# A change to a kernel

A Trainium2 kernel in raw Bass. Each change is traced through the code before it is run; then its result is given, and at the end why.

## The inputs

From the reference program:

~~~python
D_MODEL = 4096
BATCH = 1
SEQ = 256
DEPTH = 1
MLA_HEADS = 16
Q_LORA_RANK = 1024
KV_LORA_RANK = 512
QK_NOPE_DIM = 128
QK_ROPE_DIM = 64
QK_HEAD_DIM = QK_NOPE_DIM + QK_ROPE_DIM
V_HEAD_DIM = 128
MLA_WIDTH = MLA_HEADS * V_HEAD_DIM
ROPE_THETA = 10000.0
Q_BLOCK = 128
DIL_GROUPS = ((128, 1), (512, 4), (2048, 16))
N_DIL_GROUPS = 3
DSWA_HEADS_PER_GROUP = 8
DSWA_HEADS = N_DIL_GROUPS * DSWA_HEADS_PER_GROUP
DSWA_HEAD_DIM = 128
DSWA_QKV_WIDTH = DSWA_HEADS * DSWA_HEAD_DIM
DSWA_WIDTH = DSWA_HEADS_PER_GROUP * DSWA_HEAD_DIM
REL_BUCKETS = 32
REL_MAX_DISTANCE = 1024
DEEPNORM_ALPHA = (2.0 * DEPTH) ** 0.25
DEEPNORM_BETA = (8.0 * DEPTH) ** -0.25
LN_EPS = 1e-5
RMS_EPS = 1e-6
NEG_INF = -1e30
IN_SPLITS = (
    Q_LORA_RANK,
    KV_LORA_RANK + QK_ROPE_DIM,
    DSWA_QKV_WIDTH,
    DSWA_QKV_WIDTH,
    DSWA_QKV_WIDTH,
    MLA_WIDTH,
    DSWA_WIDTH,
    D_MODEL,
    D_MODEL,
)
IN_WIDTH = sum(IN_SPLITS)
DSWA_V_START = IN_OFFSETS[3]
~~~

The reference program's inputs, by name, type and shape:

~~~text
x: float32 [1, 256, 4096]
emb_ln_g: float32 [4096]
emb_ln_b: float32 [4096]
rel_bias: float32 [32, 24]
w_in: float32 [1, 4096, 22080]
q_a_norm_g: float32 [1, 1024]
w_q_b: float32 [1, 1024, 3072]
kv_a_norm_g: float32 [1, 512]
w_kv_b: float32 [1, 512, 4096]
w_o_mla: float32 [1, 2048, 4096]
w_o_dswa: float32 [1, 1024, 4096]
w_out: float32 [1, 4096, 4096]
ln_g: float32 [1, 4096]
ln_b: float32 [1, 4096]
~~~

## The kernel

This version passes the check below. Parts that the changes do not touch are left out, as marked.

~~~python
import numpy as np
from contextlib import ExitStack, contextmanager
import concourse.bass as bass
from concourse import mybir
F32 = mybir.dt.float32
F32R = mybir.dt.float32r
ALU = mybir.AluOpType
ACT = mybir.ActivationFunctionType
AX = mybir.AxisListType
P = 128
D = 4096
SEQ = 256
TT = SEQ // P
Q_RANK, KV_RANK = 1024, 512
# ... lines 15 to 27 left out
COL_DQ = COL_KVA + KV_RANK + ROPE
# ... lines 29 to 34 left out
RES, LEN = TT, P
NDR, NDL = 2 * RES - 1, 2 * LEN - 1
ROWLEN = NDR * NDL
PITCH = 768
CW = 512
RING = 4
XPARTS = D // CW
AHEAD = 3
Z_CUTS = (0, 2, 4, 8, 16, 24, 32)
WARM = 3
KT = D // P
QUAD = CW // HD
UNIT_Q = 2 * QHD
KV_PAIRS, OTHER_PAIRS, GATE_PAIRS = 6, 4, 7
PAIRS = KV_PAIRS + OTHER_PAIRS + GATE_PAIRS
QUADS = KT // 2
BLOCK_COLS = [COL_DK + CW * n for n in range(2 * KV_PAIRS)] + [COL_DQ + 4 * CW, COL_DQ + 5 * CW, COL_GD, COL_GD + CW] \
    + [COL_GM + CW, COL_GM + 2 * CW, COL_GM + 3 * CW, COL_RD + 7 * CW] \
    + [COL_RM + CW * n for n in range(8)] + [COL_RD + CW * n for n in range(1, 7)]
# ... lines 54 to 63 stand in the diff
    return (0, 2)[g] if g < 2 else (g - NQ + 1) % HIS
def hi_user_before(g):
    users = [n for n in range(max(0, g - 2 * HIS), g) if hi_buffer(n) == hi_buffer(g)]
    return users[-1] if users else None
def sevens_before(g):
    return sum(is_seven(n) for n in range(g))
def splits_before(g):
    return g + sevens_before(g)
def pair_loads(p):
    return [(0, 2, BLOCK_COLS[2 * p])] if BLOCK_COLS[2 * p + 1] == BLOCK_COLS[2 * p] + CW else \
        [(i, 1, BLOCK_COLS[2 * p + i]) for i in range(2)]
def quad_arrivals(g):
    return 16 * sum(len(pair_loads(n // QUADS)) for n in range(g % RAWS, g + 1, RAWS))
def first_sums(g):
    return 16 * sum(is_seven(n) for n in range(g % RAWS, g + 1, RAWS))
def gated_pieces(p):
    if p < KV_PAIRS + OTHER_PAIRS - 1:
        return ()
    return (1, 2) if p == KV_PAIRS + OTHER_PAIRS - 1 else (1, 2, 4)
# ... lines 83 to 93 left out
def bucket_table():
# ... lines 95 to 103 left out
    for g, (window, dil) in enumerate(GROUPS):
# ... lines 105 to 111 left out
class Section:
    def __init__(self, name, turns, chunks):
        self.name, self.turns, self.chunks = name, turns, chunks
        self.per_slot, self.per_chunk = sum(c.slots for c in chunks), len(chunks)
def sections():
# ... lines 117 to 121 left out
    half = (KV_RANK + ROPE) // 2
# ... lines 123 to 126 left out
    out = [
        Section("start", None,
                [full(COL_QA, 0, "hT")]
                + [Chunk("in", COL_KVA + half * n, 0, "h", KT // 2, 2, half, s) for n, s in ((0, "qa0"), (1, "kva0"))]
                + [full(COL_QA + CW, 0, "kva1")]),
# ... lines 132 to 144 left out
    for s in out:
        s.slot0, s.chunk0 = slot, chunk
        slot += s.per_slot * (s.turns or 1)
        chunk += s.per_chunk * (s.turns or 1)
        assert s.slot0 % RING == 0 and s.per_slot % RING == 0
        assert s.turns is None or s.per_chunk % 2 == 0
    return out, slot, chunk
SECTIONS, NSLOTS, NCHUNKS = sections()
SEC = {s.name: s for s in SECTIONS}
# ... lines 154 to 162 left out
def slots_of(section):
    n = 0
    for ci, c in enumerate(section.chunks):
        for j in range(c.slots):
            yield c, ci, j, n
            n += 1
class Steps:
    def __init__(self, engine, sem):
        self.engine, self.sem, self.n, self.i, self.per = engine, sem, 0, None, 0
    def enter(self, i, per):
        self.i, self.per, self.base = i, per, self.n
    def leave(self, turns_):
        if self.i is not None:
            assert self.n - self.base == self.per, (self.sem, self.n - self.base)
            self.n = self.base + self.per * turns_
            self.i = None
    def done(self, ins):
        ins.then_inc(self.sem, 1)
        self.n += 1
    def wait(self):
# ... lines 183 to 189 stand in the diff
ROWS = ROWS_LO + 3
def z_piece_of(k):
    return [n for n, end in enumerate(Z_CUTS[1:]) if k < end][0]
def bias_dmas(head):
    return TT if head < QUAD else 1
def bias_arrivals(head):
    return 16 * sum(bias_dmas(n) for n in range(head + 1) if n % 2 == head % 2)
def program(nc, x, emb_g, emb_b, rel_bias, w_in, qa_g, w_qb, kva_g, w_kvb, w_om, w_od, w_out, ln_g, ln_b, out):
    ident_c = nc.inline_tensor(np.eye(P, dtype=np.float32), name="identity_const").ap()
    rope_c = nc.inline_tensor(rope_table(), name="rope_const").ap()
    bucket_c = nc.inline_tensor(bucket_table(), name="bucket_const").ap()
    group_c = nc.inline_tensor(np.repeat(np.eye(NG, dtype=np.float32), GH, axis=1), name="group_const").ap()
# ... lines 202 to 207 stand in the diff
        base = (nc.sbuf_base + 31) // 32 * 32
# ... lines 209 to 218 stand in the diff
        oper_lo = sb("oper_lo", OPER + 32 * K, [P, KT, SEQ], F32R)
        w_raw = sb("w_raw", RINGS, [P, RING, 2 * CW])
        w_hi = sb("w_hi", RINGS + 16 * K, [P, RING, 2 * CW], F32R)
        w_lo = sb("w_lo", RINGS + 32 * K, [P, RING, 2 * CW], F32R)
        x_sb = sb("x_sb", R_A, [P, TT, D])
        am_hi = sb("am_hi", R_A, [P, MLA_HEADS, SEQ], F32R)
        am_lo = sb("am_lo", R_A + 16 * K, [P, MLA_HEADS, SEQ], F32R)
        resid = sb("resid", R_A, [P, TT, D])
        bucket_sb = sb("bucket_sb", R_B, [BUCKETS + NG, ROWLEN])
# ... lines 228 to 242 stand in the diff
        b_hi = sb("b_hi", R_B, [P, GH, SEQ], F32R)
        b_lo = sb("b_lo", R_B + 8 * K, [P, GH, SEQ], F32R)
        ln_g_row = sb("ln_g_row", R_B, [P, D])
        h_val = sb("h_val", R_C, [P, 4, SEQ])
        gm_sb = sb("gm_sb", R_C, [P, TT, MLA_W])
# ... lines 248 to 253 stand in the diff
        v_sb = sb("v_sb", R_C + 27 * K, [P, TT, 2, HD])
        qn_hi = sb("qn_hi", R_C + 29 * K, [P, 2, SEQ], F32R)
        a_sb = sb("a_sb", R_C, [P, TT, CW])
        dv_sb = sb("dv_sb", R_C + 4 * K, [P, TT, CW])
        dqT = sb("dqT", R_C + 8 * K, [P, QUAD, SEQ])
        dkT = sb("dkT", R_C + 12 * K, [P, QUAD, SEQ])
        o_sb = sb("o_sb", R_C + 16 * K, [P, NG, TT, QUAD, HD])
        gate_sb = sb("gate_sb", R_C + 28 * K, [P, TT, CW])
        dk_sb = sb("dk_sb", R_C + 28 * K, [P, TT, CW])
        ln_raw = sb("ln_raw", R_C, [ROWS, D])
        ln_rows_sb = sb("ln_rows_sb", R_C + 16 * K, [ROWS, D], F32R)
        o = SMALL
        ident = sb("ident", o, [P, P])
        rope_sb = sb("rope_sb", o + 512, [P, 2, TT, ROPE])
        kpeT = sb("kpeT", o + 1536, [P, SEQ], F32R)
        NV = 2 * KT + Q_RANK // P + KV_RANK // P
        gains = sb("gains", o + 2560, [P, NV])
        stat = sb("stat", o + 2880, [P, 16])
        pair = sb("pair", o + 3264, [P, TT, 2])
# ... lines 273 to 280 left out
        kva_sb = sb("kva_sb", TAIL + 1024, [P, TT, KV_RANK + ROPE])
# ... lines 282 to 293 left out
        qrope = sb("qrope", R_C + 31 * K, [P, TT, 2, ROPE])
# ... lines 295 to 298 left out
        stage = [sb(f"stage{n}", R_B + (4 + 8 * n) * K, [P, TT, CW]) for n in range(2)]
# ... lines 300 to 306 left out
        acc = [ctx.enter_context(nc.psum_tensor(f"acc{n}", [P, TT, CW], F32)) for n in range(2)]
        BK = [ctx.enter_context(nc.psum_tensor(f"bank{n}", [P, CW], F32)) for n in range(4)]
        bA, bB, bC, bD = BK
        def sem(name):
            return ctx.enter_context(nc.semaphore(name))
        w_loaded = [sem(f"w_loaded{n}") for n in range(RING)]
        w_hi_ready, w_lo_ready, slot_done, acc_free = (sem(n) for n in ("w_hi_ready", "w_lo_ready", "slot_done", "acc_free"))
        x_loaded = [sem(f"x_loaded{n}") for n in range(XPARTS)]
        consts_loaded, bias_in = sem("consts_loaded"), sem("bias_in")
        vector_step, pool_step, sqrt_ready, var_ready = (sem(n) for n in ("vector_step", "pool_step", "sqrt_ready", "var_ready"))
        gains_ps, gains_ready = sem("gains_ps"), sem("gains_ready")
        z_ready, hT_ps, hT_hi, hT_val, hT_lo = (sem(n) for n in ("z_ready", "hT_ps", "hT_hi", "hT_val", "hT_lo"))
        rows_ps, rows_ready, rows_ready2, rows_stored = (sem(n) for n in ("rows_ps", "rows_ready", "rows_ready2", "rows_stored"))
        sumsq_ready, normed, nT_ps, nT_hi, nT_val, nT_lo = (sem(n) for n in ("sumsq_ready", "normed", "nT_ps", "nT_hi", "nT_val", "nT_lo"))
        kpe_roped, kpe_ps, kpe_hi_ready, kpe_lo_ready = (sem(n) for n in ("kpe_roped", "kpe_ps", "kpe_hi_ready", "kpe_lo_ready"))
        gate_sig, gm_loaded, gm_gated = sem("gate_sig"), sem("gm_loaded"), sem("gm_gated")
        (q_evac, q_roped, qnT_ps, qpT_ps, knT_ps, qn_hi_ready, qp_hi_ready, kn_hi_ready, qk_lo_ready, scores, negmax, probs_ready,
         probsT_ps, probsT0, probsT1, o_ps, gated_ready, gT_ps, am_hi_ready, am_lo_ready) = (
            sem(n) for n in ("q_evac", "q_roped", "qnT_ps", "qpT_ps", "knT_ps", "qn_hi_ready", "qp_hi_ready", "kn_hi_ready",
                             "qk_lo_ready", "scores", "negmax", "probs_ready", "probsT_ps", "probsT0", "probsT1", "o_ps",
                             "gated_ready", "gT_ps", "am_hi_ready", "am_lo_ready"))
        (dT_ps, dTA_ready, dTB_ready, dscores, dnegmax, dprobs_ready, dprobsT_ps, dprobsT_ready, do_ps, do_ready,
         mdiff_ready, mexp_ready, mix_ready, bT_ps, b_hi_ready, b_lo_ready) = (
            sem(n) for n in ("dT_ps", "dTA_ready", "dTB_ready", "dscores", "dnegmax", "dprobs_ready", "dprobsT_ps",
                             "dprobsT_ready", "do_ps", "do_ready", "mdiff_ready", "mexp_ready", "mix_ready", "bT_ps",
                             "b_hi_ready", "b_lo_ready"))
        dk_loaded, dv_loaded, dq_loaded, gd_loaded, ym_stored = (
            sem(n) for n in ("dk_loaded", "dv_loaded", "dq_loaded", "gd_loaded", "ym_stored"))
        sig_m_loaded, ym_loaded = ([sem(f"{name}{n}") for n in range(2)] for name in ("sig_m_loaded", "ym_loaded"))
        bias_loaded = [sem(f"bias_loaded{n}") for n in range(2)]
        (r_sig, merged, mT_ps, m_hi, m_lo, h_done, ln_zeroed, ln_raw_loaded, ln_hi, ln_lo,
         last_ps, last_taken, shift_ready, shift_ps, shift_rows_ready, offsets_ps, y_done, stored) = (
            sem(n) for n in ("r_sig", "merged", "mT_ps", "m_hi", "m_lo", "h_done",
# ... lines 340 to 346 stand in the diff
            sem(n) for n in ("t_step", "t_made", "t_hi_ready", "t_lo_ready", "sum_step", "sums_ready", "q_hi_ready", "q_lo_ready",
                             "quad_done", "p1_out", "u_done", "c_done", "c_gated", "blocks_stored", "fourth_stored", "raw_free",
                             "sig_d_loaded"))
        emb_loaded, x_again, ln_g_loaded = ([sem(f"{name}{n}") for n in range(2)] for name in ("emb_loaded", "x_again", "ln_g_loaded"))
        x_rows = x[0].rearrange("(p t) d -> p t d", t=TT)
        out_rows = out[0].rearrange("(p t) d -> p t d", t=TT)
        weights = {"in": w_in[0], "qb": w_qb[0], "kvb": w_kvb[0], "om": w_om[0], "od": w_od[0], "out": w_out[0]}
        left = {"h": (oper_hi, oper_lo), "qa": (qa_hi, qa_lo), "kva": (kva_hi, kva_lo), "am": (am_hi, am_lo),
                "b": (b_hi, b_lo)}
        block = ctx.enter_context(nc.Block())
        def tok(t):
            return slice(t * P, (t + 1) * P)
        def offsets(t, n):
            return (acc[0][:, 0, :], acc[0][:, 1, :], bA[:, :], bB[:, :], bC[:, :], acc[1][:, 0, :], acc[1][:, 1, :])[(t * LAST_BLOCKS + n) % 7]
        def store(engine, t, first, n):
            cols = slice(first * CW, (first + n) * CW)
            engine.wait_ge(y_done, t * LAST_BLOCKS + first + n)
            engine.dma_start(out_rows[:, t, cols], resid[:, t, cols]).then_inc(stored, 16)
        side_banks = [b[:, :] for b in BK]
        acc_banks = [acc[n][:, t, :] for n in range(2) for t in range(TT)]
# ... lines 367 to 370 left out
        def slot_index(section, i, n):
            return at(i, section.per_slot, section.slot0 + n)
        def chunk_index(section, i, ci):
            return at(i, section.per_chunk, section.chunk0 + ci)
        def wait_slot_done(engine, section, i, n):
            engine.wait_ge(slot_done, at(i, section.per_slot, section.slot0 + n + 1))
        def wait_before_rewrite(engine, semaphore, section, i, n):
            if i is not None or section.slot0 + n >= RING:
                engine.wait_ge(semaphore, at(i, section.per_slot, section.slot0 + n - RING + 1))
        def merge_block(i, c):
            return 7 if c.side == "yd_last" else int(c.side[2:])
        def merged_tiles(i, c, j):
            return slice(4 * merge_block(i, c) + 2 * (j - 2), 4 * merge_block(i, c) + 2 * (j - 1))
        def chunk_ahead(si, n):
            s = SECTIONS[si]
            if n < s.per_slot:
                return [c for c, ci, j, m in slots_of(s) if m == n][0]
            if si + 1 == len(SECTIONS) or s.name == "start":
                return None
            c = SECTIONS[si + 1].chunks[0]
            assert s.turns is None or (c.kt, c.width) == (s.chunks[0].kt, s.chunks[0].width)
            return c
        @block.sync
        def _(sp):
            for n in range(XPARTS):
                cols = slice(n * D // XPARTS, (n + 1) * D // XPARTS)
                sp.dma_start(x_sb[:, :, cols], x_rows[:, :, cols]).then_inc(x_loaded[n], 16)
            sp.wait_ge(x_loaded[XPARTS - 4], 16)
            def quad_loads():
                for g in range(NQ):
# ... lines 401 to 410 stand in the diff
                        sp.wait_ge(raw_free, g - RAWS - (g - RAWS) // QUADS)
                    for i, n, col in pair_loads(p):
                        rows = w_in[0][2 * q * P:(2 * q + 2) * P, col:col + n * CW]
                        sp.dma_start(q_raw[g % RAWS].rearrange("p (a i) n -> p a (i n)", a=2)[:, :, i * CW:(i + n) * CW],
                                     rows.rearrange("(a p) n -> p a n", p=P)).then_inc(q_loaded[g % RAWS], 16)
                sp.wait_ge(quad_done, NQ - 2)
            for s in SECTIONS:
                if s.name == "gates":
                    quad_loads()
                with turns(nc, sp, s) as i:
                    first = [c.col if i is None else sp.snap(i * c.per + c.col) for c in s.chunks]
                    bare = [m for c, _, j, m in slots_of(s) if i is not None and j == 0 and c.col == 0]
                    for c, ci, j, n in slots_of(s):
                        if n not in bare:
                            wait_before_rewrite(sp, w_lo_ready, s, i, n + 1 if n + 1 in bare else n)
                        if s.name == "gates" and n == 3:
                            sp.wait_ge(quad_done, NQ - 1)
                        rows = weights[c.w][j * c.kt * P:(j + 1) * c.kt * P]
                        cols = rows[:, bass.ds(first[ci], c.width)]
                        ring = w_raw[:, n % RING, 0:c.kt * c.width].rearrange("p (a n) -> p a n", a=c.kt)
                        sp.dma_start(ring, cols.rearrange("(a p) n -> p a n", p=P)).then_inc(w_loaded[n % RING], 16)
            for piece in LAST_STORES[0::2]:
                store(sp, *piece)
            sp.wait_ge(stored, 16 * len(LAST_STORES))
        @block.tensor
        def _(pe):
            def product(s, i, c, ci, j, n):
                if j == 0 and (i is not None or s.chunk0 + ci >= 2):
                    pe.wait_ge(acc_free, at(i, s.per_chunk, s.chunk0 + ci - 1))
                pe.wait_ge(w_lo_ready, at(i, s.per_slot, s.slot0 + n + 1))
                hi, lo = left[c.left]
                result = acc[(s.chunk0 + ci) % 2]
# ... lines 443 to 452 left out
                ins.then_inc(slot_done, 1)
# ... lines 454 to 457 left out
            def direct_quad(p, q):
                g = p * QUADS + q
                raw_lo, hi = q_low[g % RAWS], q_hi[hi_buffer(g)]
                banks = direct_banks(p)
                pe.wait_ge(q_lo_ready, splits_before(g + 1))
                if q:
# ... lines 464 to 466 left out
                    ins.then_inc(raw_free, 1)
                    for i, t, a in parts:
                        y, k = banks[2 * i + t], 2 * q + a
                        pe.matmul(y, oper_hi[:, k, tok(t)], hi[:, 2 * a + i, :], start=False, stop=False)
                        ins = pe.matmul(y, oper_lo[:, k, tok(t)], hi[:, 2 * a + i, :], start=False, stop=q == QUADS - 1 and a == 1)
# ... lines 472 to 485 left out
            def seven_quad(p, q):
                g, n = p * QUADS + q, SEVEN.index(q)
                raw_lo, hi = q_low[g % RAWS], q_hi[hi_buffer(g)]
                sum_lo = q_sum_low[sevens_before(g) % 2]
                first, last = n == 0, n == len(SEVEN) - 1
                p2, p3, p4, x = direct_banks(p)
                p1, p6, p7, p5 = mixed_banks(p)
                if p == 0 and first:
                    pe.wait_ge(acc_free, 4)
                    pe.wait_ge(t_lo_ready, len(SEVEN))
# ... lines 496 to 499 left out
                four = ((p1, oper_hi[:, k1, tok(0)], oper_lo[:, k1, tok(0)]), (p5, t_hi[:, n, 0, :], t_lo[:, n, 0, :]),
                        (p2, oper_hi[:, k2, tok(0)], oper_lo[:, k2, tok(0)]), (p4, t_hi[:, n, 3, :], t_lo[:, n, 3, :]))
                for m, (y, b_hi_, b_lo_) in enumerate(four):
                    ins = pe.matmul(y, b_hi_, raw_lo[:, m, :], start=m < 2 and first, stop=False)
                ins.then_inc(raw_free, 1)
                for m, (y, b_hi_, b_lo_) in enumerate(four):
# ... lines 506 to 508 left out
                three(p6, t_hi[:, n, 2, :], t_lo[:, n, 2, :], hi[:, 4, :], sum_lo[:, 0, :], first, last)
                three(p7, t_hi[:, n, 1, :], t_lo[:, n, 1, :], hi[:, 5, :], sum_lo[:, 1, :], first, last)
                three(p3, oper_hi[:, k2, tok(1)], oper_lo[:, k2, tok(1)], hi[:, 6, :], sum_lo[:, 2, :], False, False).then_inc(quad_done, 1)
            def column_pairs():
                pe.wait_ge(nT_val, KV_RANK // P)
                pe.wait_ge(kpe_lo_ready, 1)
                for p in range(PAIRS):
                    for q in range(QUADS):
                        if q in SEVEN:
# ... lines 518 to 522 left out
            def last_slots(s, j0):
                for t in range(TT):
                    for j in range(j0, KT // 2):
                        if t == 0:
                            pe.wait_ge(w_lo_ready, s.slot0 + j + 1)
                        for a in range(2):
                            k, y = 2 * j + a, acc[1][:, t, :]
# ... lines 530 to 545 left out
            def first_product(j, c):
# ... lines 547 to 552 left out
                for a in range(2):
                    for t in range(TT):
                        y, k = acc[0][:, t, :], 2 * j + a
# ... lines 556 to 560 left out
                for a in range(2):
                    for t in range(TT):
                        y, k = acc[0][:, t, :], 2 * j + a
                        ins = pe.matmul(y, oper_lo[:, k, tok(t)], wh[a], start=False, stop=k == KT - 1)
                ins.then_inc(slot_done, 1)
# ... lines 566 to 582 left out
            def mla_side(step, unit1, head1, chunks):
                if step == 1:
                    pe.wait_ge(q_roped, unit1)
                    pe.wait_ge(acc_free, chunks)
# ... lines 587 to 630 left out
            def heads_T(g, i, free):
                pe.wait_ge(acc_free, free)
# ... lines 633 to 635 left out
                for n, (src, bank) in enumerate(((dk_sb, bA), (dk_sb, bB), (a_sb, bC), (a_sb, bD))):
# ... lines 637 to 675 left out
            def side(s, i, c, ci, j):
                if c.side == "qa0" and j == 2:
                    bias_rows()
                elif c.side == "kva1":
# ... lines 680 to 685 left out
                    if j == 8:
                        pe.wait_ge(kpe_roped, 1)
                        for t in range(TT):
                            ins = pe.transpose(bC[0:ROPE, tok(t)], kva_sb[:, t, KV_RANK:KV_RANK + ROPE], ident)
                        ins.then_inc(kpe_ps, 1)
                elif c.side == "qa1":
# ... lines 692 to 694 left out
                    if 6 <= j < 10:
                        norm_pair(qa_sb, j - 6, j - 4)
                elif c.side == "gm0" and j == 0:
                    pe.wait_ge(kpe_lo_ready, 1)
                elif c.side in ("mla", "mla_kv", "mla_last"):
                    step = j + 4 if c.side == "mla_kv" else j
                    unit = i if i is not None else MLA_HEADS // 2 - (1 if c.side == "mla_last" else 2)
                    mla_side(step, unit + 1, unit * 2 + 1, unit * 2 + SEC["mla"].chunk0)
# ... lines 703 to 716 left out
                        for t in range(TT):
                            f = 2 * (j - 2) + hh
                            ins = pe.transpose(BK[j - 2][:, hh * SEQ + t * P:hh * SEQ + (t + 1) * P],
                                               ym[merge_block(i, c) % 2][:, t, f * P:(f + 1) * P], ident)
                    ins.then_inc(mT_ps, 1)
            pe.wait_ge(consts_loaded, 80)
            pe.transpose(bD[:, 0:NV], vecs[:, :], ident[0:NV, 0:NV]).then_inc(gains_ps, 1)
            pe.wait_ge(x_loaded[XPARTS - 2], 16)
            for n in range(WARM):
                pe.matmul(bC[:, :], ident[:, :], ident.rearrange("p (a n) -> p a n", a=1).broadcast_to([P, CW // P, P]), start=True, stop=True)
            for s in SECTIONS:
                if s.name == "gates":
                    column_pairs()
                with turns(nc, pe, s) as i:
                    for c, ci, j, n in slots_of(s):
                        if c.side == "hT":
                            if j == 1:
                                pe.wait_ge(gains_ready, 1)
                            first_product(j, c)
# ... lines 736 to 741 stand in the diff
                            pe.wait_ge(b_lo_ready, GH // 2)
                        if s.name == "out0":
                            pe.wait_ge(m_lo, j + 1)
                        if s is SECTIONS[-1] and j >= c.slots - RING:
                            if j == c.slots - RING:
                                last_slots(s, j)
                            continue
                        product(s, i, c, ci, j, n)
                        side(s, i, c, ci, j)
            def shift_to_rows(t):
                pe.wait_ge(shift_ready, t + 1)
                pe.transpose(bD[0:ROWS, tok(t)], shift_cols[:, t, 0:ROWS], ident).then_inc(shift_ps, 1)
            def offset_block(t, n):
                e = t * LAST_BLOCKS + n
                if e == 0:
                    pe.wait_ge(ln_lo, 4)
                pe.wait_ge(shift_rows_ready, t + 1)
                if e in (5, 6):
                    pe.wait_ge(last_taken, e - 4)
# ... lines 761 to 772 left out
        def _(act):
# ... lines 774 to 778 left out
            def split_hi(s, i, c, n):
                act.wait_ge(w_loaded[n % RING], at(i, s.per_slot // RING * 16, ((s.slot0 + n) // RING + 1) * 16))
                wait_before_rewrite(act, slot_done, s, i, n)
# ... lines 782 to 800 left out
            def t_high(n):
                act.wait_ge(t_made, n + 1)
                act.activation(t_hi[:, n, :, :], t_val[:, :, :], ACT.Copy).then_inc(t_hi_ready, 1)
            def quad_high(g):
                r, h = g % RAWS, hi_buffer(g)
                if hi_user_before(g) is not None:
                    act.wait_ge(quad_done, hi_user_before(g) + 1)
                elif g:
                    act.wait_ge(w_lo_ready, SEC["start"].per_slot)
                    act.wait_ge(slot_done, SEC["start"].per_slot - 1)
                if is_seven(g):
# ... lines 812 to 814 left out
                act.activation(q_hi[h][:, 0:4, :], q_raw[r][:, :, :], ACT.Copy).then_inc(q_hi_ready, 1)
                if is_seven(g):
                    act.wait_ge(sums_ready, sevens_before(g) + 1)
                    act.activation(q_hi[h][:, 4:7, :], q_sum[sevens_before(g) % 2][:, :, :], ACT.Copy).then_inc(q_hi_ready, 1)
            def first_product_out(p):
                act.wait_ge(quad_done, p * QUADS + QUADS - 1)
# ... lines 821 to 824 left out
            def gate_pair(p):
                for n in gated_pieces(p):
                    c = {1: c_sb[3], 2: c_sb[2], 4: c_first[:, :, :]}[n]
                    act.wait_ge(c_done, 4 * p + n)
                    act.activation(c, c, ACT.Sigmoid).then_inc(c_gated, 1)
            def column_pairs():
                for g in range(NQ):
                    p, q = g // QUADS, g % QUADS
# ... lines 833 to 838 left out
                act.wait_ge(quad_done, NQ - 1)
                for n in range(AHEAD):
                    split_hi(SEC["gates"], None, SEC["gates"].chunks[0], n)
                gate_pair(PAIRS - 1)
            def norm_val(gain0, b, event):
                act.wait_ge(nT_ps, event + 1)
                for a in range(2):
                    k = 2 * b + a
                    if event >= 2:
                        act.wait_ge(nT_lo, 2 * event + a - 3)
# ... lines 849 to 875 left out
            def att(g, i, j):
                kw = SEQ if g == 0 else P
                if j == 2:
                    for n, (dst, bank) in enumerate(((dkT, bA), (dqT, bC))):
# ... lines 880 to 894 left out
            def side(s, i, c, ci, j, n):
                if (c.side, j) in T_STEPS:
                    t_high(T_STEPS.index((c.side, j)))
# ... lines 898 to 900 left out
                elif c.side == "qa0" and j == 2:
# ... lines 902 to 904 left out
                elif c.side == "kva1":
                    if j == 1:
                        act.wait_ge(acc_free, 3)
                        sums_of_squares(kva_sb, KV_RANK, 0)
# ... lines 909 to 915 left out
                elif c.side == "qa1":
                    if j == 1:
                        act.wait_ge(qa_loaded, 16)
                        sums_of_squares(qa_sb, Q_RANK, 1)
# ... lines 920 to 927 left out
                elif c.side == "gm0" and j == 0:
                    wait_slot_done(act, s, i, n - 1)
                    act.activation(gm_sb[:, :, 0:CW], acc[(s.chunk0 + ci - 1) % 2][:, :, :], ACT.Sigmoid).then_inc(gate_sig, 1)
# ... lines 931 to 950 left out
                elif c.side == "rd0" and j == 0:
                    wait_slot_done(act, s, i, n - 1)
                    act.activation(sig_d, acc[(s.chunk0 + ci - 1) % 2][:, :, :], ACT.Sigmoid).then_inc(r_sig, 1)
# ... lines 954 to 976 left out
            for si, s in enumerate(SECTIONS):
# ... lines 978 to 994 left out
        def _(dve):
            steps = Steps(dve, vector_step)
            def split_lo(s, i, c, n):
                dve.wait_ge(w_hi_ready, at(i, s.per_slot, s.slot0 + n + 1))
                wait_before_rewrite(dve, slot_done, s, i, n)
# ... lines 1000 to 1027 left out
            def evacuate(s, i, n, pieces):
# ... lines 1029 to 1031 left out
                ins.then_inc(acc_free, 1)
            def t_values(n):
                k = 2 * SEVEN[n]
# ... lines 1035 to 1037 left out
                dve.tensor_tensor(h_pair[:, :, :], oper_hi[:, k:k + 2, :].bitcast(F32), oper_lo[:, k:k + 2, :].bitcast(F32),
                                  ALU.add).then_inc(t_step, 1)
                b11, b12, b21, b22 = (h_pair[:, a, tok(t)] for a in range(2) for t in range(TT))
                t1, t3, t2, t4 = (t_val[:, m, :] for m in range(4))
# ... lines 1042 to 1049 left out
            def t_low(n):
                dve.wait_ge(t_hi_ready, n + 1)
                dve.tensor_tensor(t_lo[:, n, :, :], t_val[:, :, :], t_hi[:, n, :, :].bitcast(F32), ALU.subtract).then_inc(t_lo_ready, 1)
            def quad_sums(g):
                r, m = g % RAWS, sevens_before(g)
                raw, out_ = q_raw[r], q_sum[m % 2]
                dve.wait_ge(s1_made[r], first_sums(g))
                if m >= 2:
                    before = [n for n in range(g) if is_seven(n)][-2]
# ... lines 1059 to 1063 left out
            def quad_low(g):
                r, h = g % RAWS, hi_buffer(g)
                dve.wait_ge(q_hi_ready, splits_before(g) + 1)
                if is_seven(g):
                    dve.wait_ge(sums_ready, sevens_before(g) + 1)
                dve.tensor_tensor(q_low[r], q_raw[r], q_hi[h][:, 0:4, :].bitcast(F32), ALU.subtract).then_inc(q_lo_ready, 1)
                if is_seven(g):
# ... lines 1071 to 1073 left out
            def mixed_out(p):
                p1, p6, p7, p5 = mixed_banks(p)
                c0, c1, c2, c3 = c_sb
                dve.wait_ge(p1_out, p + 1)
                dve.tensor_tensor(c1, c0, p6, ALU.add).then_inc(u_done, 1)
                dve.wait_ge(u_done, 4 * p + 1)
                dve.tensor_tensor(c2, c1, p7, ALU.add).then_inc(u_done, 1)
                dve.wait_ge(u_done, 4 * p + 2)
                dve.tensor_tensor(c1, c1, p5, ALU.add).then_inc(u_done, 1)
                dve.tensor_tensor(c3, c2, p5, ALU.add).then_inc(u_done, 1)
            def direct_out(p):
                p2, p3, p4, x = direct_banks(p)
                c0, c1, c2, c3 = c_sb
                dve.wait_ge(quad_done, (p + 1) * QUADS)
                dve.wait_ge(u_done, 4 * (p + 1))
                dve.tensor_tensor(c3, x, c3, ALU.add).then_inc(c_done, 1)
                dve.tensor_tensor(c2, p4, c2, ALU.add).then_inc(c_done, 1)
                dve.tensor_tensor(c0, p2, c0, ALU.add).then_inc(c_done, 1)
                dve.tensor_tensor(c1, p3, c1, ALU.add).then_inc(c_done, 1)
# ... lines 1093 to 1111 stand in the diff
                direct_out(PAIRS - 1)
                split_lo(SEC["gates"], None, SEC["gates"].chunks[0], 2)
            def scale_latent(src, width, event, part):
                if part == 0:
                    dve.wait_ge(sumsq_ready, TT * event)
                    dve.tensor_scalar(stat[:, 0:2], stat[:, 4:6], 1.0 / width, RMS_EPS, ALU.mult, ALU.add).then_inc(var_ready, 1)
                elif part == 1:
                    after_root(event + 1)
                else:
                    for t in range(TT):
                        ins = dve.tensor_scalar(src[:, t, 0:width], src[:, t, 0:width], stat[:, 6 + t:7 + t], None, ALU.mult)
                    ins.then_inc(normed, 1)
            def norm_split(hi, lo, b, event):
                for a in range(2):
                    k, v = 2 * b + a, n_val[:, (2 * event + a) % 4, :]
                    dve.wait_ge(nT_val, 2 * event + a + 1)
                    dve.tensor_copy(hi[:, k, :], v).then_inc(nT_hi, 1)
                    dve.wait_ge(nT_hi, 2 * event + a + 1)
                    dve.tensor_tensor(lo[:, k, :], v, hi[:, k, :].bitcast(F32), ALU.subtract).then_inc(nT_lo, 1)
            def silu(dst, src, sigmoids):
                dve.wait_ge(gate_sig, sigmoids)
                dve.tensor_tensor(dst, dst, src, ALU.mult).then_inc(acc_free, 1)
# ... lines 1134 to 1171 left out
            def evacuate_q(s, i, n):
                wait_slot_done(dve, s, i, n - 1)
                a = acc[SEC["unit0"].chunk0 % 2][:, :, 0:UNIT_Q].rearrange("p t (h d) -> p t h d", h=2)
                unit1 = at(i, 1, {"unit0": 1, "mla": 2, "mla7": 8}[s.name])
                dve.tensor_copy(q_nope, a[:, :, :, 0:NOPE])
                dve.tensor_copy(q_rope, a[:, :, :, NOPE:QHD]).then_inc(acc_free, 1)
            def evacuate_kv(s, i, n):
                wait_slot_done(dve, s, i, n - 1)
                a = acc[(SEC["unit0"].chunk0 + 1) % 2][:, :, :].rearrange("p t (h x d) -> p t h x d", h=2, x=2)
# ... lines 1181 to 1183 left out
                ins.then_inc(acc_free, 1)
            def att(g, s, i, j):
                kw = SEQ if g == 0 else P
                if j == 2:
                    for n, (dst, bank) in enumerate(((dkT, bB), (dqT, bD))):
# ... lines 1189 to 1216 left out
            def side(s, i, c, ci, j, n):
                prev = acc[(s.chunk0 + ci - 1) % 2]
                free1 = chunk_index(s, i, ci)
                if (c.side, j) in T_STEPS:
                    t_values(T_STEPS.index((c.side, j)))
                if (c.side, j - 1) in T_STEPS:
                    t_low(T_STEPS.index((c.side, j - 1)))
# ... lines 1224 to 1228 left out
                elif c.side == "kva0":
                    half = (KV_RANK + ROPE) // 2
                    if j == 0:
                        evacuate(s, i, n, [(kva_sb[:, :, 0:half], prev[:, :, 0:half])])
                elif c.side == "kva1":
                    half = (KV_RANK + ROPE) // 2
                    if j == 0:
                        evacuate(s, i, n, [(kva_sb[:, :, half:2 * half], prev[:, :, 0:half])])
                    if j in (3, 4, 5):
                        scale_latent(kva_sb, KV_RANK, 1, j - 3)
                    if j in (6, 7):
                        norm_split(kva_hi, kva_lo, j - 6, j - 6)
# ... lines 1241 to 1244 left out
                elif c.side == "qa0":
                    if j == 0:
                        evacuate(s, i, n, [(qa_sb[:, :, 0:CW], prev[:, :, :])])
# ... lines 1248 to 1251 left out
                elif c.side == "qa1":
                    if j in (3, 4, 5):
                        scale_latent(qa_sb, Q_RANK, 2, j - 3)
# ... lines 1255 to 1291 left out
                elif c.side == "rd0" and j == 0:
                    dve.wait_ge(r_sig, 1)
                    dve.sem_inc(acc_free, 1)
                elif c.side[:2] == "yd":
                    if j == 0:
# ... lines 1297 to 1301 left out
                        dve.tensor_tensor(sig_d, prev[:, :, :], sig_d, ALU.mult).then_inc(acc_free, 1)
                        dve.wait_ge(ym_loaded[block % 2], 16 * (block // 2 + 1))
                        dve.wait_ge(acc_free, free1)
# ... lines 1305 to 1343 left out
            def residual(s, i, n, block0, prev):
                dve.wait_ge(slot_done, at(i, s.per_slot, s.slot0 + n))
                blocks = SEC["out"].per_chunk
# ... lines 1347 to 1349 left out
                dve.scalar_tensor_tensor(out=y, in0=y, scalar=ALPHA, in1=prev[:, :, :], op0=ALU.mult,
                                         op1=ALU.add).then_inc(acc_free, 1)
                dve.wait_ge(acc_free, at(i, blocks, SEC["out0"].chunk0 + block0 + 1))
# ... lines 1353 to 1361 left out
            def gated_out(s, i, n, m, prev):
                wait_slot_done(dve, s, i, n - 1)
                dve.wait_ge(sig_m_loaded[m % 2], at(i, 32, 16 * (m // 2 + 1)))
                dve.tensor_tensor(stage[m % 2], prev[:, :, :], stage[m % 2], ALU.mult).then_inc(acc_free, 1)
# ... lines 1366 to 1433 left out
            for si, s in enumerate(SECTIONS):
# ... lines 1435 to 1444 left out
            def last_stats(t):
# ... lines 1446 to 1450 left out
                dve.scalar_tensor_tensor(out=y, in0=y, scalar=ALPHA, in1=acc[1][:, t, :], op0=ALU.mult,
# ... lines 1452 to 1499 left out
        def _(pool):
# ... lines 1501 to 1525 left out
                    off = ROWLEN - 1 - ((n - t) * NDL + 2 * (LEN - 1))
                    src = bass.AP(tensor=bias_rows_d.tensor, offset=first + off, ap=[[1, P], [NDL, n], [1, P]])
                    pool.dma_start(dst, src).then_inc(bias_loaded[b], 16)
            pool.wait_ge(rows_ready, 1)
            pool.wait_ge(rows_ready2, 1)
            pool.wait_ge(bias_in, 64)
            pool.dma_start(bias_rows_d[:, 0:ROWLEN], rowsb[:, 0:ROWLEN]).then_inc(rows_stored, 16)
            pool.wait_ge(normed, 1)
            rotate(kva_sb[:, :, KV_RANK:KV_RANK + ROPE], ropet, kpe_roped, None)
            def first_sum(g):
                raw = q_raw[g % RAWS]
                pool.wait_ge(q_loaded[g % RAWS], quad_arrivals(g))
                p, q = g // QUADS, g % QUADS
                below = w_in[0][(2 * q + 1) * P:(2 * q + 2) * P, BLOCK_COLS[2 * p + 1]:BLOCK_COLS[2 * p + 1] + CW]
                pool.dma_start(raw[:, 1, :], below, accum_op=ALU.add).then_inc(s1_made[g % RAWS], 16)
            def store_pair(p):
                dst = blocks_d[2 * p:2 * p + 2].rearrange("i p t n -> p i t n")
                for n, (piece, c) in enumerate(((dst[:, 1, 1, :], c_sb[3]), (dst[:, 1, 0, :], c_sb[2]), (dst[:, 0, :, :], c_first[:, :, :]))):
                    if (1, 2, 4)[n] in gated_pieces(p):
                        pool.wait_ge(c_gated, gated_before(p) + n + 1)
# ... lines 1546 to 1562 stand in the diff
            pool.wait_ge(quad_done, NQ)
            for k in range(3):
                pool.dma_start(gm_sb[:, :, (k + 1) * CW:(k + 2) * CW], blocks_d[GM_BLOCK + k]).then_inc(gm_loaded, 16)
            pool.wait_ge(rows_stored, 16)
            shape = [P, TT, 2, ROPE]
            for n, (turns_, chunks0) in enumerate(((None, SEC["unit0"].chunk0 + 1), (6, SEC["mla"].chunk0 + 1), (None, SEC["mla7"].chunk0 + 1))):
                def one(i):
                    pool.wait_ge(acc_free, at(i, 2, chunks0))
                    rotate(q_rope, qrope, q_roped, shape)
                if turns_ is None:
                    one(None)
                else:
                    with pool.Fori(0, turns_) as i:
                        steps.enter(i, POOL_STEPS["mla"])
                        one(i)
                    steps.leave(turns_)
            pool.wait_ge(am_lo_ready, MLA_HEADS // 2)
            def load_sig_m(n):
                if n < D // CW:
                    pool.dma_start(stage[n % 2][:, :, :], blocks_d[RM_BLOCK + n]).then_inc(sig_m_loaded[n % 2], 16)
            def store_gated(n):
                pool.wait_ge(acc_free, SEC["dswa"].chunk0 + SEC["dswa"].per_chunk * (n // 4) + n % 4 + 2)
# ... lines 1585 to 1590 left out
            for u, (quad, g) in enumerate(units):
# ... lines 1592 to 1627 left out
            first = SEC["out0"].slot0
# ... lines 1629 to 1632 left out
            for n in range(D // CW):
                cols = slice(n * CW, (n + 1) * CW)
                pool.wait_ge(slot_done, first + (KT // 2) * n)
# ... lines 1636 to 1638 left out
                for row, vec in enumerate((emb_g, emb_b)):
                    pool.dma_start(emb_rows[n % 2][:, row, :], vec[cols].rearrange("(a n) -> a n", a=1).broadcast_to([P, CW])
                                   ).then_inc(emb_loaded[n % 2], 16)
                pool.wait_ge(slot_done, first + (KT // 2) * n + 3)
                pool.dma_start(ln_g_row[:, cols], ln_g[0:1, cols].broadcast_to([P, CW])).then_inc(ln_g_loaded[n % 2], 16)
                if n == 2:
                    pool.wait_ge(ln_zeroed, 1)
                    for at_ in (0, ROWS_LO):
                        pool.dma_start(ln_raw[at_:at_ + 2, :], ln_g[0:1, :].broadcast_to([2, D])).then_inc(ln_raw_loaded, 16)
                        pool.dma_start(ln_raw[at_ + 2:at_ + 3, :], ln_b[0:1, :]).then_inc(ln_raw_loaded, 16)
def kernel(x, emb_ln_g, emb_ln_b, rel_bias, w_in, q_a_norm_g, w_q_b, kv_a_norm_g, w_kv_b, w_o_mla, w_o_dswa, w_out,
# ... lines 1650 to 1657 left out
    for name, value in given.items():
        a = np.ascontiguousarray(value)
        arrays[f"in_{name}"] = a
        args.append(nc.dram_tensor(f"in_{name}", a.shape, mybir.dt.from_np(a.dtype), kind="ExternalInput").ap())
    out = nc.dram_tensor("out_h", (1, SEQ, D), F32, kind="ExternalOutput").ap()
    program(nc, *args, out)
    return run(nc, [arrays], core_ids=[0]).results[0]["out_h"]
~~~

## The check

Each version is built for the chip and then run in the instruction-level simulator with its race detector on. The run must end, and the outputs must be finite and agree with the reference within bounds. A version can fail by a data race, a semaphore race, a deadlock, NaN or inf, wrong values, a read of memory that it has not written, or a refusal by the build. The simulator fills memory that was never written with NaN and refuses most reads of bytes that still belong to an earlier tile.

## Change 1, to the kernel above

~~~diff
--- before.py
+++ after.py
@@ -54,10 +54,10 @@
 K_BLOCK, V_BLOCK, DQ_BLOCK, GD_BLOCK, GM_BLOCK, RM_BLOCK = 0, KV_PAIRS, 2 * KV_PAIRS, 2 * KV_PAIRS + 2, 2 * KV_PAIRS + 4, 2 * KV_PAIRS + 8
 RD_BLOCKS = [None] + [RM_BLOCK + 7 + n for n in range(1, 7)] + [GM_BLOCK + 3]
 QUADS = KT // 2
-SEVEN = (2, 4, 5, 7, 9, 11, 13, 14)
+SEVEN = (2, 4, 5, 7, 8, 10, 11, 13, 14)
 NQ = PAIRS * QUADS
 RAWS, HIS = 6, 3
-QA_RAW = RAWS - 1
+KVA_RAW, QA_RAW = 2, RAWS - 1
 def is_seven(g):
     return g % QUADS in SEVEN
 def hi_buffer(g):
@@ -183,7 +183,7 @@
         self.engine.wait_ge(self.sem, at(self.i, self.per, self.n))
 VECTOR_STEPS = {"mla": 3, "dswa": 37, "out": 8}
 POOL_STEPS = {"mla": 2}
-T_STEPS = (("qa0", 5), ("qa0", 8), ("qa0", 11), ("qa0", 14), ("kva0", 4), ("kva0", 8), ("kva0", 12), ("kva1", 12))
+T_STEPS = (("qa0", 5), ("qa0", 8), ("qa0", 11), ("qa0", 14), ("kva0", 3), ("kva0", 6), ("kva0", 9), ("kva0", 12), ("kva1", 12))
 LAST_BLOCKS = D // CW
 LAST_STORES = tuple((t, first, n) for t in range(TT) for first, n in ((0, 1), (1, 2), (3, 2), (5, 2), (7, 1)))
 ROWS_LO = 32
@@ -202,6 +202,7 @@
     blocks_d = nc.dram_tensor("pair_blocks", (2 * PAIRS, P, TT, CW), F32).ap()
     gated_mla_d = nc.dram_tensor("gated_mla", (D // CW, P, TT, CW), F32).ap()
     qa_d = nc.dram_tensor("latent_queries", (P, TT, Q_RANK), F32).ap()
+    kva_d = nc.dram_tensor("latent_keys", (P, 2, KV_RANK // P, SEQ), F32).ap()
     bias_rows_d = nc.dram_tensor("bias_rows", (NG * GH, PITCH), F32).ap()
     with ExitStack() as ctx:
         K = 1024
@@ -209,10 +210,9 @@
         OPER = base
         RINGS = OPER + 64 * K
         R_A = RINGS + 48 * K
-        R_B = R_A + 36 * K
+        R_B = R_A + 40 * K
         R_C = R_B + 16 * K
-        R_D = R_C + 32 * K
-        SMALL = R_D + 8 * K
+        SMALL = R_C + 32 * K
         def sb(name, at_, shape, dt=F32):
             return nc.alloc_sbuf_tensor_at(name, shape, dt, offset=at_).ap()
         oper_hi = sb("oper_hi", OPER, [P, KT, SEQ], F32R)
@@ -228,15 +228,15 @@
         rowsb = sb("rowsb", R_B + 4 * K, [NG * GH, PITCH])
         relb = sb("relb", R_B + 8 * K, [BUCKETS + NG, NG * GH])
         t_hi = sb("t_hi", R_A, [P, len(SEVEN), 4, P], F32R)
-        t_lo = sb("t_lo", R_A + 16 * K, [P, len(SEVEN), 4, P], F32R)
-        h_pair = sb("h_pair", R_A + 32 * K, [P, 2, SEQ])
-        t_val = sb("t_val", R_A + 34 * K, [P, 4, P])
-        q_raw = [sb(f"q_raw{n}", at_, [P, 4, CW]) for n, at_ in enumerate((R_B, R_B + 8 * K, RINGS + 32 * K, RINGS + 40 * K, R_D, R_C + 24 * K))]
-        q_low = [sb(f"q_low{n}", at_, [P, 4, CW], F32R) for n, at_ in enumerate((R_B, R_B + 8 * K, RINGS + 32 * K, RINGS + 40 * K, R_D, R_C + 24 * K))]
+        t_lo = sb("t_lo", R_A + 2 * len(SEVEN) * K, [P, len(SEVEN), 4, P], F32R)
+        h_pair = sb("h_pair", R_A + 4 * len(SEVEN) * K, [P, 2, SEQ])
+        t_val = sb("t_val", R_A + (4 * len(SEVEN) + 2) * K, [P, 4, P])
+        q_raw = [sb(f"q_raw{n}", at_, [P, 4, CW]) for n, at_ in enumerate((R_B, R_B + 8 * K, R_C + 16 * K, RINGS + 32 * K, RINGS + 40 * K, R_C + 24 * K))]
+        q_low = [sb(f"q_low{n}", at_, [P, 4, CW], F32R) for n, at_ in enumerate((R_B, R_B + 8 * K, R_C + 16 * K, RINGS + 32 * K, RINGS + 40 * K, R_C + 24 * K))]
         q_hi = [sb(f"q_hi{n}", at_, [P, 7, CW], F32R) for n, at_ in enumerate((R_C, RINGS, RINGS + 14 * K))]
         q_sum = [sb(f"q_sum{n}", SMALL + 3328 + n * 6 * K, [P, 3, CW]) for n in range(2)]
         q_sum_low = [sb(f"q_sum_low{n}", SMALL + 3328 + n * 6 * K, [P, 3, CW], F32R) for n in range(2)]
-        c_first = sb("c_first", R_A + 32 * K, [P, 2, CW])
+        c_first = sb("c_first", R_A + 4 * len(SEVEN) * K, [P, 2, CW])
         c_sb = [c_first[:, 0, :], c_first[:, 1, :], sb("c_third", R_C + 14 * K, [P, CW]), sb("c_fourth", RINGS + 28 * K, [P, CW])]
         qa_hi = sb("qa_hi", R_B, [P, Q_RANK // P, SEQ], F32R)
         qa_lo = sb("qa_lo", R_B + 8 * K, [P, Q_RANK // P, SEQ], F32R)
@@ -248,6 +248,7 @@
         gm_sig = sb("gm_sig", R_A, [P, 3, TT, CW])
         kva_hi = sb("kva_hi", R_C + 16 * K, [P, KV_RANK // P, SEQ], F32R)
         kva_lo = sb("kva_lo", R_C + 20 * K, [P, KV_RANK // P, SEQ], F32R)
+        kva_both = sb("kva_both", R_C + 16 * K, [P, 2, KV_RANK // P, SEQ])
         qa_sb = sb("qa_sb", R_C + 24 * K, [P, TT, Q_RANK])
         q_nope = sb("q_nope", R_C + 24 * K, [P, TT, 2, NOPE])
         q_rope = sb("q_rope", R_C + 26 * K, [P, TT, 2, ROPE])
@@ -340,7 +341,7 @@
                              "ln_zeroed", "ln_raw_loaded", "ln_hi", "ln_lo", "last_ps", "last_taken", "shift_ready", "shift_ps",
                              "shift_rows_ready", "offsets_ps", "y_done", "stored"))
         q_loaded = [sem(f"q_loaded{n}") for n in range(RAWS)]
-        qa_stored, qa_loaded = sem("qa_stored"), sem("qa_loaded")
+        qa_stored, qa_loaded, kva_stored, kva_loaded = (sem(n) for n in ("qa_stored", "qa_loaded", "kva_stored", "kva_loaded"))
         s1_made = [sem(f"s1_made{n}") for n in range(RAWS)]
         (t_step, t_made, t_hi_ready, t_lo_ready, sum_step, sums_ready, q_hi_ready, q_lo_ready, quad_done, p1_out, u_done, c_done,
          c_gated, blocks_stored, fourth_stored, raw_free, sig_d_loaded) = (
@@ -401,10 +402,12 @@
                     p, q = g // QUADS, g % QUADS
                     if g == 0:
                         sp.wait_ge(rows_stored, 16)
-                    elif g in (2, 3):
-                        sp.wait_ge(slot_done, SEC["start"].per_slot - (2 if g == 2 else 0))
+                    elif g == KVA_RAW:
+                        sp.wait_ge(kva_stored, 16)
+                    elif g in (3, 4):
+                        sp.wait_ge(slot_done, SEC["start"].per_slot - (2 if g == 3 else 0))
                     elif g == QA_RAW:
-                        sp.wait_ge(qa_stored, 16)
+                        sp.wait_ge(qa_stored, 32)
                     elif g >= RAWS and (g - RAWS) % QUADS == 0:
                         sp.wait_ge(quad_done, g - RAWS + 1)
                     elif g >= RAWS:
@@ -736,6 +739,7 @@
                             continue
                         if s.name == "unit0" and j == 0:
                             pe.wait_ge(nT_lo, (Q_RANK + KV_RANK) // P)
+                            pe.wait_ge(kva_loaded, 16)
                         if c.left == "am" and j == 0:
                             pe.wait_ge(am_lo_ready, MLA_HEADS // 2)
                         if c.left == "b" and j == 0:
@@ -1093,19 +1097,19 @@
             def column_pairs():
                 for g in range(NQ):
                     p, q = g // QUADS, g % QUADS
-                    sums_late = p > 0 and q == SEVEN[0] + 1
+                    sums_late = q == SEVEN[0] + 1 if p else q == 1
                     if g + 1 < NQ and is_seven(g + 1) and not sums_late:
                         quad_sums(g + 1)
                     if p and q == 2:
                         direct_out(p - 1)
                     quad_low(g)
-                    if sums_late:
+                    if g == 1:
+                        dve.wait_ge(slot_done, SEC["start"].per_slot)
+                        dve.tensor_copy(qa_sb[:, :, CW:2 * CW], acc[1][:, :, :]).then_inc(acc_free, 1)
+                    if sums_late and is_seven(g + 1):
                         quad_sums(g + 1)
                     if p and q == 0:
                         mixed_out(p - 1)
-                    if g == 1:
-                        dve.wait_ge(slot_done, SEC["start"].per_slot)
-                        dve.tensor_copy(qa_sb[:, :, CW:2 * CW], acc[1][:, :, :]).then_inc(acc_free, 1)
                 mixed_out(PAIRS - 1)
                 for n in range(2):
                     split_lo(SEC["gates"], None, SEC["gates"].chunks[0], n)
@@ -1546,17 +1550,25 @@
                     else:
                         pool.wait_ge(c_done, 4 * p + (1, 2, 4)[n])
                     pool.dma_start(piece, c).then_inc(blocks_stored if n else fourth_stored, 16)
+            pool.wait_ge(acc_free, 1)
+            pool.dma_start(qa_d[:, :, 0:CW], qa_sb[:, :, 0:CW]).then_inc(qa_stored, 16)
+            pool.wait_ge(nT_lo, KV_RANK // P)
+            pool.dma_start(kva_d[:, :, :, :], kva_both[:, :, :, :]).then_inc(kva_stored, 16)
             for g in range(NQ):
                 if is_seven(g):
                     first_sum(g)
                 if g == SEVEN[0]:
                     pool.wait_ge(acc_free, 4)
-                    pool.dma_start(qa_d[:, :, :], qa_sb[:, :, :]).then_inc(qa_stored, 16)
+                    pool.dma_start(qa_d[:, :, CW:2 * CW], qa_sb[:, :, CW:2 * CW]).then_inc(qa_stored, 16)
                 if g >= QUADS and g % QUADS == SEVEN[4]:
                     store_pair(g // QUADS - 1)
-            last_user = NQ - 1 - (NQ - 1 - QA_RAW) % RAWS
-            pool.wait_ge(raw_free, last_user - last_user // QUADS)
-            pool.dma_start(qa_sb[:, :, :], qa_d[:, :, :]).then_inc(qa_loaded, 16)
+            for buffer in (KVA_RAW, QA_RAW):
+                last_user = NQ - 1 - (NQ - 1 - buffer) % RAWS
+                pool.wait_ge(raw_free, last_user - last_user // QUADS)
+                if buffer == QA_RAW:
+                    pool.dma_start(qa_sb[:, :, :], qa_d[:, :, :]).then_inc(qa_loaded, 16)
+                else:
+                    pool.dma_start(kva_both[:, :, :, :], kva_d[:, :, :, :]).then_inc(kva_loaded, 16)
             store_pair(PAIRS - 1)
             pool.wait_ge(fourth_stored, 16 * PAIRS)
             pool.wait_ge(blocks_stored, 32 * PAIRS)
~~~

### Trace

1. The diff, hunk by hunk.
- `SEVEN` grows from 8 to 9 entries, and `KVA_RAW = 2` is new.
- `T_STEPS` grows to 9 pairs.
- DRAM tensor `kva_d` is added.
- `R_A` grows to 40 KiB, `R_D` goes, and `SMALL` moves to `R_C + 32 * K`.
- `t_lo`, `h_pair`, `t_val` and `c_first` move. `q_raw`/`q_low` are reordered, with buffer 2 at `R_C + 16 * K`.
- `kva_both` aliases `kva_hi` and `kva_lo`.
- Semaphores `kva_stored` and `kva_loaded` are added.
- SP waits change for g = 2, 3, 4 and 5.
- PE gains `kva_loaded` at unit0.
- DVE's order at g = 1 changes.
- Pool splits the qa store, stores kva, and reloads both.

2. Space. Nine `t_hi` entries take 9·4·128·4 = 18 KiB, and so do `t_lo`. `h_pair` fills 36–38 KiB of R_A, `t_val` 38–40, and `c_first` 36–40. The region ends exactly where R_B begins. From R_A to SMALL it was 36+16+32+8 = 92 KiB and is now 40+16+32 = 88, so the total shrinks. Does a printed R_C tensor pass 32 KiB? `qrope` ends at 31+1, `gate_sb` at 28+4, `ln_rows_sb` at 16+16; none passes. Whether a left-out line still names `R_D` cannot be seen.

3. T steps. The quarter-width chunks have 16 slots, so kva0 at 3, 6, 9, 12 exists and `t_low` falls at 4, 7, 10, 13. The last is kva1 12, with its low part at 13. `t_val` is single, and each low part precedes the next `t_values` on DVE's program. PE waits `pe.wait_ge(t_lo_ready, len(SEVEN))`, now 9, and nine increments come. `c_first` lies over `h_pair`/`t_val`, but its first write follows pair 0's seven quads, which need all nine. That closes.

4. Does the load of quad 2 overwrite live kva data? Buffer 2 is R_C+16..24 KiB, exactly kva_hi (16–20) and kva_lo (20–24). SP waits `sp.wait_ge(kva_stored, 16)`. Pool issues that store after `pool.wait_ge(nT_lo, KV_RANK // P)`, which is 4. Events 0 and 1 are kva, each giving two increments, at kva1 j = 6 and 7; qa's events come later. Each lo waits for its `nT_hi`, so both halves are written. `kva_both` and `kva_d` are both [128, 2, 4, 256], so hi and lo map to indices 0 and 1.

5. The split qa store. `acc_free` counts: qa0 j = 0 evacuates `qa_sb[:, :, 0:CW]` (1), kva0 (2), kva1 (3), and the copy at g = 1 (4). Pool's first store waits 1 and reads columns 0–511. The second waits 4 and reads columns 512–1023. The DVE copy writes only the latter, so the first store meets no writer. Can the two increments be confused? SP waits `qa_stored` 32, the full sum of both. The DMA page's warning about two transfers on one semaphore concerns a partial count; 32 is complete.

6. Buffers 3 and 4. g = 3 loads RINGS+32 KiB, which is w_lo slots 0 and 1, after slot_done reaches per_slot−2. `per_slot % RING == 0` puts the last use of slots 0 and 1 at per_slot−4 and −3. g = 4 covers slots 2 and 3 and waits for per_slot. The right waits moved along with the buffers.

7. Start of `column_pairs`. DVE at g = 0 does `quad_low(0)`. At g = 1, `sums_late` is true, so it does `quad_low(1)`, the wait for slot_done, the copy (acc_free 4), then `quad_sums(2)`. That needs s1_made[2] from Pool's `first_sum(2)`, which needs quad 2 loaded, which needs kva_stored. None of these waits on the copy. ACT's second half of quad 2 waits `sums_ready` 1, which then arrives. PE's first seven quad waits acc_free 4, already given. Pool then stores qa's second half and SP's g = 5 goes. No cycle.

8. A middle trip. Sevens now include 7, 8 and 10, 11. At g = 7 DVE does `quad_sums(8)` before `quad_low(7)`. Its two-buffer wait names `before[-2]`, which is 5, and `quad_low(5)` is long issued. At g = 10, `quad_sums(11)` waits on quad 8, also issued. For p > 0 and q = 3, `quad_sums(4)` comes after `quad_low(3)`; the new guard passes because 4 is seven. At p = 0, q = 3 the sum is taken early, and the same condition excludes the late call, so none is done twice. Counts `sevens_before` and `first_sums` derive from the tuple.

9. `store_pair` moves from q = 9 to `SEVEN[4]` = 8. It needs c_done from `direct_out(p - 1)`, which DVE does at q = 2, and for gated pieces `c_gated`. Where ACT calls `gate_pair` inside the loop is left out. If it stood at q = 10 or later, Pool would hold back `first_sum(10)`, which ACT's `quad_high(10)` needs. The printed lines do not decide that; c_done being ready from q = 2 makes an earlier call likely.

10. PE flags. `n == 0` is quad 2 and `n == 8` is quad 14; quads 0, 1 and 15 stay direct. Every quad with q > 0 still gives one `raw_free`, so `g - RAWS - (g - RAWS) // QUADS` holds: for g = 22, g' = 16 takes the quad_done branch instead; for g = 23, 17−1 = 16 increments through quad 17.

11. The reload. For buffer 2, 271 − (269 mod 6 = 5) gives 266, with wait 266−16 = 250. Quads 0 to 266 number 267, less 17 with q = 0, giving 250. For buffer 5: 269 and 253. No later load uses buffer 2, since 272 is past the end. So the DMA writes after the last PE read of `q_low[2]`, and DVE's and ACT's uses precede that read. Is the DRAM read ordered after the kva store? kva_stored reaches SP, its load raises q_loaded[2], and Pool waits on that in `first_sum(2)`, since 2 is seven. Quad 5 does the same for qa.

12. Readers of the restored data. `kva_hi`/`kva_lo` are the left operand only of kvb chunks, and unit0 is the first section with one. PE waits `kva_loaded` 16 at each j == 0 there, before its products. The bytes return under an F32 alias and are read as F32R; they were rounded when stored, so the values are exact. Whether the builder objects to a DMA as last writer, the Trainium skill does not say.

13. End of the pairs. `split_lo` for gates overwrites buffers 3 and 4, last used by quads 267 and 268. DVE has by then passed `mixed_out(PAIRS - 1)`, whose `p1_out` follows ACT's wait on quad_done 271, covering quads to 270. The later last users, one quad on from before, are still covered. `w_raw` slots overlie only `q_hi` 1 and 2, unchanged.

14. Weighing. No fault was found in the printed lines. The riskiest access is quad 2's load over the kva latents, closed by `sp.wait_ge(kva_stored, 16)` and, on return, `pe.wait_ge(kva_loaded, 16)`. Remaining doubt lies in the unseen place of ACT's `gate_pair` (a hang) and the F32 DMA into F32R operands. The forecast is a pass.

Verdict before the run: it passes the check (chance of passing: 83 in 100).

### Result

The version read memory that it had not written, or went out of bounds.

~~~text
RuntimeError: Attempt to read data for sbuf tensor kva_both_97 (id: 54) accessed memory that's potentially conflicting with
  - kva_hi_95 (line 217, 
~~~

## Trying a fix

The message says that a read of `kva_both_97` (id 54) meets bytes held by `kva_hi_95`. Line 217 is the allocation inside `sb`; the rest is cut. `norm_split` writes `kva_hi` at R_C+16..20 KiB and `kva_lo` at 20..24 through their own handles. After `nT_lo` reaches 4, Pool's new store reads all 8 KiB through `kva_both`, which nothing has written by then. Waits cannot cure this, because ownership goes by tensor. The reload has the same slip reversed: it writes `kva_both`, while PE reads `kva_hi` and `kva_lo`. Both transfers must name the two latents. Two DMAs each way then make both counts 32. The F32R destination stays with Pool, whose DMAs may cast, as the Trainium skill's DMA page says. The `qa_sb` transfers already keep one handle.

~~~diff
--- before.py
+++ after.py
@@ -249,5 +249,4 @@
         kva_hi = sb("kva_hi", R_C + 16 * K, [P, KV_RANK // P, SEQ], F32R)
         kva_lo = sb("kva_lo", R_C + 20 * K, [P, KV_RANK // P, SEQ], F32R)
-        kva_both = sb("kva_both", R_C + 16 * K, [P, 2, KV_RANK // P, SEQ])
         qa_sb = sb("qa_sb", R_C + 24 * K, [P, TT, Q_RANK])
         q_nope = sb("q_nope", R_C + 24 * K, [P, TT, 2, NOPE])
@@ -404,5 +403,5 @@
                         sp.wait_ge(rows_stored, 16)
                     elif g == KVA_RAW:
-                        sp.wait_ge(kva_stored, 16)
+                        sp.wait_ge(kva_stored, 32)
                     elif g in (3, 4):
                         sp.wait_ge(slot_done, SEC["start"].per_slot - (2 if g == 3 else 0))
@@ -740,5 +739,5 @@
                         if s.name == "unit0" and j == 0:
                             pe.wait_ge(nT_lo, (Q_RANK + KV_RANK) // P)
-                            pe.wait_ge(kva_loaded, 16)
+                            pe.wait_ge(kva_loaded, 32)
                         if c.left == "am" and j == 0:
                             pe.wait_ge(am_lo_ready, MLA_HEADS // 2)
@@ -1554,5 +1553,6 @@
             pool.dma_start(qa_d[:, :, 0:CW], qa_sb[:, :, 0:CW]).then_inc(qa_stored, 16)
             pool.wait_ge(nT_lo, KV_RANK // P)
-            pool.dma_start(kva_d[:, :, :, :], kva_both[:, :, :, :]).then_inc(kva_stored, 16)
+            for n, latent in enumerate((kva_hi, kva_lo)):
+                pool.dma_start(kva_d[:, n, :, :], latent[:, :, :]).then_inc(kva_stored, 16)
             for g in range(NQ):
                 if is_seven(g):
@@ -1569,5 +1569,6 @@
                     pool.dma_start(qa_sb[:, :, :], qa_d[:, :, :]).then_inc(qa_loaded, 16)
                 else:
-                    pool.dma_start(kva_both[:, :, :, :], kva_d[:, :, :, :]).then_inc(kva_loaded, 16)
+                    for n, latent in enumerate((kva_hi, kva_lo)):
+                        pool.dma_start(latent[:, :, :], kva_d[:, n, :, :]).then_inc(kva_loaded, 16)
             store_pair(PAIRS - 1)
             pool.wait_ge(fourth_stored, 16 * PAIRS)
~~~

Every access to the latents now uses the handle that the products use, and both waits ask for the full 32, so neither half can be missed. No space is added. The new risk is the F32 to F32R DMA: its cast should return already rounded values unchanged, but the build or simulator may refuse it. A later fault may also have been hidden, since the run stopped before the column pairs. A pass is more likely than not. Chance of passing: 74 in 100.

The patched version passed the check.

The run confirms that storing and reloading the latents through `kva_hi` and `kva_lo` is accepted, with both waits at 32 and the F32 to F32R reload; it was not run on a chip. The patch quiets the check while the program moves the same bytes as before. It gives up the single DMA each way. The reload half was never tested alone.

## Why change 1 failed

The deciding rule is the stated check's: most reads are refused while their bytes still belong to an earlier tile. Before the change nothing else in the printed lines used R_C+16..24 KiB during the column pairs, so the latents stayed in place and were read only under the names that wrote them.

Only the checker objects, as the code shows: [P, 2, 4, 256] covers exactly the two 4 KiB tensors, and `pool.wait_ge(nT_lo, KV_RANK // P)` follows every write of both. A chip run is not shown.

The trace in hindsight. Step 4 failed. It showed that both halves are written and concluded that "hi and lo map to indices 0 and 1". That settles address and order, but assumes that a read under a new tensor name is accepted. The shared offsets, DVE's `dve.tensor_copy(hi[:, k, :], v)` and the check's sentence about an earlier tile were enough to foresee the refusal.

Step 12 came close with "The bytes return under an F32 alias", but asked only about dtype and the last writer. Step 14 then took the two waits as closing the access; a wait gives order and does not change which tensor owns the bytes. The doubt about a DMA as last writer is answered: in the patched version DMAs write the F32R tensors `kva_hi` and `kva_lo` from F32 data, and it passes.

Step 9's doubt about `gate_pair` stands unchanged in the patched version, so it was no fault there. Step 3's "quarter-width" is wrong: the kva chunk is 288 columns wide. Its count of 16 slots holds.

To carry over. When a change moves data through a newly declared tensor laid over existing ones, check for each read that the bytes were last written under that same tensor; matching offsets and a correct wait do not satisfy this check, while naming the original tensors in both transfers passed.
